# A change to a kernel

A Trainium2 kernel in raw Bass. Each change is traced through the code before it is run; then its result is given, and at the end why.

## The inputs

From the reference program:

~~~python
D_MODEL = 2048
BATCH = 1
SEQ = 512
DEPTH = 1
HEAD_DIM = 128
MIX_W = D_MODEL
RET_HEADS = (MIX_W // 2) // HEAD_DIM
RET_W = RET_HEADS * HEAD_DIM
RET_CHUNK = 128
DSA_HEADS = (MIX_W // 2) // HEAD_DIM
DSA_KV_HEADS = 2
DSA_W = DSA_HEADS * HEAD_DIM
DSA_KV_W = DSA_KV_HEADS * HEAD_DIM
IDX_HEADS = 16
IDX_DIM = 64
TOPK_MAX = 256
Q_BLOCK = 128
D_FF = 4 * D_MODEL
N_MOD = 6
IN_SPLITS = (RET_W, RET_W, RET_W, RET_W,
             DSA_W, DSA_KV_W, DSA_KV_W,
             IDX_HEADS * IDX_DIM, IDX_DIM, IDX_HEADS)
IN_WIDTH = sum(IN_SPLITS)
EPS = 1e-6
kernel_name = "hybrid_retention_dsa_adaln_block"
_drawn_inputs = setup_inputs
def setup_inputs(seed: int = 0) -> dict:
    key = jax.random.key(seed)
    ks = jax.random.split(key, 16)
    nrm = jax.random.normal
    f32 = jnp.float32
    return {
        "x": nrm(ks[0], (BATCH, SEQ, D_MODEL), f32),
        "c": nrm(ks[1], (BATCH, D_MODEL), f32),
        "w_ada": nrm(ks[2], (DEPTH, D_MODEL, N_MOD * D_MODEL), f32) * (0.5 * D_MODEL ** -0.5),
        "b_ada": nrm(ks[3], (DEPTH, N_MOD * D_MODEL), f32) * 0.01,
        "norm1_g": 1.0 + 0.02 * nrm(ks[4], (DEPTH, D_MODEL), f32),
        "norm2_g": 1.0 + 0.02 * nrm(ks[5], (DEPTH, D_MODEL), f32),
        "w_in": nrm(ks[6], (DEPTH, D_MODEL, IN_WIDTH), f32) * (D_MODEL ** -0.5),
        "ret_beta": 1.0 + 0.02 * nrm(ks[7], (DEPTH, RET_W), f32),
        "q_norm_g": 1.0 + 0.02 * nrm(ks[8], (DEPTH, HEAD_DIM), f32),
        "k_norm_g": 1.0 + 0.02 * nrm(ks[9], (DEPTH, HEAD_DIM), f32),
        "idx_k_norm_g": 1.0 + 0.02 * nrm(ks[10], (DEPTH, IDX_DIM), f32),
        "dsa_beta": 1.0 + 0.02 * nrm(ks[11], (DEPTH, DSA_W), f32),
        "w_out": nrm(ks[12], (DEPTH, MIX_W, D_MODEL), f32) * (MIX_W ** -0.5),
        "w_mlp1": nrm(ks[13], (DEPTH, D_MODEL, D_FF), f32) * (D_MODEL ** -0.5),
        "w_mlp2": nrm(ks[14], (DEPTH, D_FF, D_MODEL), f32) * (D_FF ** -0.5),
    }
def setup_inputs(seed=0):
    import zlib
    import numpy as np
    out = dict(_drawn_inputs(seed))
    spreads = {}
    factors = {'b_ada': 3.281,
     'norm1_g': 8.0,
     'norm2_g': 21.226,
     'ret_beta': 36.558,
     'q_norm_g': 8.0,
     'k_norm_g': 8.0,
     'idx_k_norm_g': 8.0,
     'dsa_beta': 25.912}
    for name, (base, spread) in spreads.items():
        noise = np.random.default_rng([zlib.crc32(name.encode()), seed]).standard_normal(out[name].shape)
        drawn = base * np.exp(spread * noise) if base else spread * noise
        out[name] = __import__('jax').numpy.asarray(drawn.astype(out[name].dtype))
    for name, factor in factors.items():
        out[name] = (out[name] * factor).astype(out[name].dtype)
    return out
~~~

## The kernel

This version passes the check below. Parts that the changes do not touch are left out, as marked.

~~~python
import math
import numpy as np
import concourse.bass as bass
from concourse import mybir
F32 = mybir.dt.float32
F32R = mybir.dt.float32r
ALU = mybir.AluOpType
ACT = mybir.ActivationFunctionType
P = 128
L = 512
D = 2048
NB = L // P
KT = D // P
FF = 4 * D
# ... lines 15 to 19 left out
TOPK = L // 4
# ... lines 21 to 26 left out
COL_IQ = COL_DK + 2 * KV * P
# ... lines 28 to 32 left out
C_ID, C_CAUSAL, C_NEG, C_ONES, C_COS, C_SIN, C_QDEC, C_KDEC, C_END = (
    0, 128, 256, 384, 512, 768, 1024, 1056, 1088)
U_SMALL, U_IQ, U_LOOP, PER_G = 4, 5, 7, 10
IQ_EARLY = 3
# ... lines 37 to 40 left out
U_WO = U_LOOP + KV * PER_G
U_MLP = U_WO + 8
# ... lines 43 to 45 left out
Q_LOOP, Q_WO, Q_MLP = 4 * U_LOOP, 4 * U_WO, 4 * U_MLP
PER_GQ = 4 * PER_G
LOGITS_AT = (20, 24, 28, 32)
TURNS_AT = (23, 27, 30, 35)
OUTS_AT = (24, 28, 31, 36)
Q_TURN_AT = 11
Q_TOPK = 30
# ... lines 53 to 62 stand in the diff
    eng.wait_ge(sem, value)
class Steps:
    def __init__(self, eng, sem):
        self.eng, self.sem, self.n = eng, sem, 0
    def step(self, ins):
        ins.then_inc(self.sem, 1)
        self.n += 1
    def link(self, ins):
        self.step(ins)
        self.eng.wait_ge(self.sem, self.n)
    def wait(self):
        self.eng.wait_ge(self.sem, self.n)
def build(nc, x, vecs, b_ada, consts, w_ada, w_in, w_out, w_mlp1, w_mlp2, out):
    base = 16512
    def at(name, offset, shape, dt=F32):
        return nc.alloc_sbuf_tensor_at(name, shape, dt, offset=base + offset)
    h = at("h", 0, [P, KT, 2, L], F32R)
# ... lines 80 to 82 left out
    XR = 131072
    resid = at("resid", XR, [P, KT, L])
    iqT = at("iqT", XR, [P, 8, L])
    y_raw = at("y_raw", XR, [P, HEADS, L])
    kT = at("kT", XR + 16384, [P, KV, L])
    v_nat = at("v_nat", XR + 20480, [P, NB, KV * P])
    qT = at("qT", XR + 24576, [P, PER_KV, L])
    RB = XR + 32768
# ... lines 91 to 100 left out
    csilu = small("csilu", 2, KT)
# ... lines 102 to 105 left out
    m8 = small("m8", 8)
    bn6 = small("bn6", NB, 6)
# ... lines 108 to 115 stand in the diff
    nat = at("nat", RC + 22528, [P, NB, L])
    prob = at("prob", RC + 22528, [P, 1280])
    k_nat = at("k_nat", RC + 22528, [P, NB, KV * P])
    ik_nat = at("ik_nat", RC + 26624, [P, NB, IDX_DIM])
    ik2 = at("ik2", RC + 27648, [P, NB, 2, IDX_DIM])
    ikT = at("ikT", RC + 30720, [P, L])
    v_cur = at("v_cur", RC + 32768, [P, NB, P])
    rstd1 = at("rstd1", RC + 32768, [P, L])
    x_junk = at("x_junk", RC + 12288, [P, D])
    rows = at("rows", RC + 20480, [P, 2, P])
    rot = at("rot", RC + 34816, [P, 2, 256])
    junk = at("junk", RC + 34816, [P, L])
    shift_part = at("shift_part", RC + 34816, [P, L])
    c_wide = at("c_wide", RC + 2048, [P, KT, 32])
    stage = at("stage", RC + 36864, [P, 2, L])
    tmp1 = at("tmp1", RC + 36864, [P, 2, L])
    diag1 = at("diag1", RC + 36864, [P, NB, P])
    x_nat = at("x_nat", 65536 + 16384, [P, 2, D])
    first = [at("ada_first0", 12 * 4096, [P, 2048]), at("ada_first1", 14 * 4096, [P, 2048]),
             at("ada_first2", RC + 4096, [P, 2048]), at("ada_first3", RC + 22528, [P, 2048])]
    ret = at("ret", RC, [P, 3, 4, NB, P])
    qkT = at("qkT", RC + 24576, [P, 2, L])
    innerT = at("innerT", RC + 28672, [P, L])
    state = at("state", RC + 30720, [P, 3, P])
    z = at("z", RC + 32768, [P, NB, P])
    gate_e = [at("gate_e0", RC + 34816, [P, L]), at("gate_e1", RC + 38912, [P, L])]
    ss = at("ss", RC, [P, L])
    diag2 = at("diag2", RC + 2048, [P, NB, P])
    mid = at("mid", RC, [P, 8, 2, L], F32R)
    relu = at("relu", RC + 32768, [P, 2, L])
    out_nat = at("out_nat", RC + 32768, [P, 2, L])
    sq = at("sq", RC + 36864, [P, 2, L])
    pj = nc.alloc_psum_tensor("pj", [P, 4, L], F32)
    pa = nc.alloc_psum_tensor("pa", [P, 4, L], F32)
    xT_dram = nc.dram_tensor("xT_dram", (P, KT, L), F32).ap()
    ret_dram = nc.dram_tensor("ret_dram", (4, L, HW), F32).ap()
    ident, causal = con[:, C_ID:C_ID + P], con[:, C_CAUSAL:C_CAUSAL + P]
    neg, ones = con[:, C_NEG:C_NEG + P], con[:, C_ONES:C_ONES + P]
    sem = nc.alloc_semaphore
    const_landed, rows_landed = sem("const_landed"), sem("rows_landed")
    x_landed = [sem("x_landed0"), sem("x_landed1")]
    first_landed = [sem(f"first_landed{i}") for i in range(4)]
    ada_landed = [sem("ada_landed0"), sem("ada_landed1")]
# ... lines 159 to 168 left out
    x_turned, x_taken = sem("x_turned"), sem("x_taken")
    x_squared = sem("x_squared")
# ... lines 171 to 180 stand in the diff
    k_ready, k_turned, kT_ready = sem("k_ready"), sem("k_turned"), sem("kT_ready")
    iq_ready, idx_done, idx_taken = sem("iq_ready"), sem("idx_done"), sem("idx_taken")
# ... lines 183 to 204 left out
    ada_v = w_ada.rearrange("(k p) n -> p k n", p=P)
    def unit_source(u):
# ... lines 207 to 210 left out
        if u < U_LOOP:
            k, col = 8 * (u - U_IQ), COL_IQ + IQ_EARLY * P
        elif u < U_WO:
            g, m = divmod(u - U_LOOP, PER_G)
            first_col = {GR_DQ: COL_DQ, GR_RG: COL_RG, GR_RQ: COL_RQ, GR_RK: COL_RK, GR_RV: COL_RV}[m // 2]
            k, col = 8 * (m % 2), first_col + 512 * g
        else:
            half_, v = divmod(u - U_WO, 4)
            return w_out_v[:, 8 * (1 - half_):8 * (2 - half_), 512 * v:512 * v + 512]
        return w_in_v[:, k:k + 8, col:col + 512]
# ... lines 221 to 238 left out
    MASK_AT = [0, 128, 384, 768]
    SCORE_AT = [0, 0, 256, 640]
    LOGIT_AT = [(0, 0), (1, 0), (0, 128), (2, 0)]
    TURN_AT = [(0, 0), (1, 0), (2, 0), (1, 384)]
    PT_AT = [0, 512, 896, 1152]
    TURN_ORDER = (0, 1, 3, 2)
    ITEMS = [(i, 2 * t + m) for part in range(2) for i in (1, 2, 3)
             for t in IQ_ORDER[4 * part:4 * part + 4] for m in range(2)]
    def items_at(q):
# ... lines 248 to 268 stand in the diff
                sp.dma_start(ret_dram[gr - 1, P * tb:P * tb + P, 512 * g:512 * g + 512],
                             stage[:, use % 2, :]).then_inc(ret_stored[use % 2], 16)
            def store_nat(kind, g, taken, count):
                sp.wait_ge(taken, count)
                sp.dma_start(ret_dram[kind, :, 512 * g:512 * g + 512].rearrange("(b p) n -> p b n", p=P),
                             nat[:]).then_inc(nat_stored, 16)
            def load_head(k):
# ... lines 276 to 282 stand in the diff
                    sp.wait_ge(ret_stored[s], 64 * (g + 1))
                sp.wait_ge(nat_stored, 32 * (g + 1))
                for kind in range(4):
                    sp.dma_start(ret[:, k % 3, kind], ret_dram[kind, :, P * k:P * k + P]
                                 .rearrange("(b p) d -> p b d", p=P)).then_inc(ret_landed[k % 3], 16)
            def slot(q):
                if Q_LOOP <= q < Q_WO:
                    g, r = divmod(q - Q_LOOP, PER_GQ)
                    if r == 15:
                        store_nat(0, g, proj_free, 8 + 16 * g + 8)
                    if r in (23, 31):
                        for tb in range(NB):
# ... lines 295 to 302 stand in the diff
                        load_head(k)
                    sp.wait_ge(yd_ready, HEADS)
                    sp.wait_ge(xT_stored, 16)
                    sp.dma_start(resid[:], xT_dram).then_inc(resid_landed, 16)
                for k in {U_WO: (3,), U_WO + 1: (4, 5), U_WO + 2: (6, 7)}.get(u, ()):
                    load_head(k)
            def load_unit(u):
                need(sp, lo_done, 4 * (u - 1))
                rows, width = (4, EARLY) if u < U_SMALL else (KT, LATE) if u == U_SMALL else (8, 512)
# ... lines 312 to 319 stand in the diff
            sp.dma_start(con[:], consts).then_inc(const_landed, 16)
            for s in range(2):
                sp.dma_start(x_nat[:, s, :], x[P * s:P * s + P, :]).then_inc(x_landed[s], 16)
            for t in range(4):
                first_piece(0, t)
            for s in range(2):
                sp.wait_ge(x_turned, 4 * s + 4)
                sp.wait_ge(x_squared, s + 1)
                sp.dma_start(x_nat[:, s, :], x[P * (s + 2):P * (s + 3), :]).then_inc(x_landed[s], 16)
# ... lines 329 to 331 left out
            for cc in range(1, 4):
                for t in range(8):
                    if t == 4:
                        if cc == 1:
                            sp.wait_ge(x_turned, 16)
                            sp.wait_ge(x_squared, 4)
# ... lines 338 to 343 stand in the diff
                load_unit(u)
                for q in range(4 * (u - 2), 4 * (u - 1)):
                    slot(q)
                after_unit(u - 2)
            with sp.Fori(0, STEPS) as c:
                for m in range(PER_C):
                    u = U_MLP + m
                    sp.wait_ge(lo_done, 4 * (u - 1) + 4 * PER_C * c)
                    if m < 4:
                        a, hf = divmod(m, 2)
                        src = w1_v[:, 8 * hf:8 * hf + 8, bass.ds(1024 * c + 512 * a, 512)]
                    else:
                        src = w2_v[:, bass.ds(8 * c, 8), 512 * (m - 4):512 * (m - 3)]
                    sp.dma_start(raw[:, u % 2, :].rearrange("p (k n) -> p k n", k=8),
                                 src).then_inc(raw_landed[u % 2], 16)
        @block.scalar
        def _(act):
            def split_hi(u, j, trip=0):
                need(act, chunk_used, 4 * (u - 1) + j + 1 + 4 * PER_C * trip)
# ... lines 363 to 372 stand in the diff
                               bias=mod[:, kt:kt + 1]).then_inc(h_hi, 1)
            def softmax_exp(hd):
                act.wait_ge(logits_ready, hd + 1)
                for i in range(NB):
                    at_ = MASK_AT[i]
                    act.activation(prob[:, at_:at_ + span(i)], prob[:, at_:at_ + span(i)], ACT.Exp,
                                   bias=mx[:, 4 + i:5 + i], accum_out=sums[:, i:i + 1]).then_inc(exp_done, 1)
            def take_pT(hd):
                for kb in TURN_ORDER:
                    (bank, col), width = TURN_AT[kb], L - P * kb
                    act.wait_ge(p_turned, 3 * hd + bank + 1)
                    act.activation(pT[:, PT_AT[kb]:PT_AT[kb] + width], pa[:, bank, col:col + width],
                                   ACT.Copy).then_inc(pT_ready, 1)
            def take_iq(tile, place, bank, q):
# ... lines 387 to 390 left out
                act.activation(iqT[:, tile, :], bank, ACT.Copy).then_inc(iq_ready, 1)
            def take_group(g, group, done):
                for tb in range(NB):
                    if tb < 3:
                        act.wait_ge(proj_done, 3 * (1 + group + 5 * g) + tb + 1)
                    else:
                        act.wait_ge(chunk_used, Q_LOOP + PER_GQ * g + 8 * group + 8)
                    if tb == 0 and group == 0:
                        need(act, nat_stored, 32 * g)
# ... lines 400 to 404 left out
                    act.activation(nat[:, tb, :], pj[:, tb, :], ACT.Copy).then_inc(done, 1)
            def before_split(q):
                if Q_LOOP <= q < Q_WO:
                    g, r = divmod(q - Q_LOOP, PER_GQ)
                    if r in (7, 15):
# ... lines 410 to 421 stand in the diff
                act.activation(gate_e[k % 2][:], ret[:, k % 3, 0].rearrange("p b d -> p (b d)"), ACT.Exp,
                               scale=-1.0).then_inc(rg_exp, 1)
            def index_relu(n):
                i, hh = ITEMS[n]
                act.wait_ge(idx_done, n + 1)
# ... lines 427 to 435 stand in the diff
                if q == Q_IQ - 1:
                    take_iq(IQ_ORDER[3], 3, pa[:, 3, :], q)
                if Q_IQ + 4 <= q < Q_LOOP:
# ... lines 439 to 442 left out
                if Q_LOOP <= q < Q_WO:
                    g, r = divmod(q - Q_LOOP, PER_GQ)
                    if r in LOGITS_AT:
# ... lines 446 to 454 stand in the diff
                    for t in range(HEADS):
                        act.activation(h[:, 8 + t, HI, :], y_raw[:, t, :], ACT.Copy).then_inc(yd_hi, 1)
# ... lines 457 to 459 left out
                if Q_WO <= q < Q_WO + 16 and q % 2 == 0:
                    for b in range(2):
                        act.wait_ge(qk_turned, q - Q_WO + b + 1)
                        act.activation(qkT[:, b, :], pa[:, b, :], ACT.Copy).then_inc(qkT_ready, 1)
# ... lines 464 to 467 left out
            def retention_hi(k):
                act.wait_ge(z_turned, k + 1)
                act.activation(h[:, k, HI, :], pa[:, 0, :], ACT.Copy,
                               scale=vec[:, V_RB + k:V_RB + k + 1]).then_inc(yr_hi, 1)
# ... lines 472 to 474 left out
            act.activation(csilu[:, 1, :], vec[:, V_C:V_C + KT], ACT.Exp, scale=-1.0).then_inc(silu_exp, 1)
            for tb in range(NB):
                act.wait_ge(x_landed[tb % 2], 16 * (tb // 2 + 1))
                need(act, x_squared, tb)
                act.activation(x_junk[:], x_nat[:, tb % 2, :], ACT.Square,
                               accum_out=ms[:, tb:tb + 1]).then_inc(x_squared, 1)
                for q in range(4):
                    act.wait_ge(x_turned, 4 * tb + q + 1)
                    act.activation(resid[:, 4 * q:4 * q + 4, P * tb:P * tb + P],
# ... lines 484 to 496 stand in the diff
                slot(q - 4)
            for j in range(4):
# ... lines 499 to 503 left out
            def relu_tile(n, c):
                a, j = divmod(n, 4)
# ... lines 506 to 511 left out
            def mid_high(n, c):
                act.wait_ge(sq_ready, 8 * c + n + 1)
                act.activation(mid[:, n, HI, :], sq[:, n % 2, :], ACT.Copy).then_inc(mid_hi, 1)
            def output(t):
                act.wait_ge(out_turned, t + 1)
                need(act, out_stored[t % 2], 16 * (t // 2))
                act.activation(out_nat[:, t % 2, :], (pa if t // 4 % 2 else pj)[:, t % 4, :],
                               ACT.Copy).then_inc(out_ready, 1)
# ... lines 520 to 544 left out
        def _(pool):
# ... lines 546 to 549 left out
            powers = [0]
            def root(dst, src, width):
# ... lines 552 to 570 stand in the diff
                    root(ms[:, 0:NB], ms[:, 0:NB], NB)
                if Q_LOOP <= q < Q_WO and (q - Q_LOOP) % PER_GQ == 8:
# ... lines 573 to 593 left out
        def _(dve):
            own = Steps(dve, dve_step)
            dve.memset(half[:], -0.5).then_inc(half_set, 1)
            own.step(dve.memset(c_wide[:], 0.0))
# ... lines 598 to 602 left out
            own.link(dve.tensor_scalar(csilu[:, 1, :], csilu[:, 1, :], 1.0, None, ALU.add))
            own.link(dve.reciprocal(csilu[:, 1, :], csilu[:, 1, :]))
            dve.tensor_tensor(csilu[:, 0, :], csilu[:, 1, :], vec[:, V_C:V_C + KT], ALU.mult).then_inc(silu_ready, 1)
            dve.wait_ge(silu_ready, 1)
            own.wait()
            dve.tensor_copy(c_wide[:, :, 0], csilu[:, 0, :]).then_inc(c_wide_ready, 1)
            def take_mod(n):
                col = 2 * KT + 4 * n
                dve.wait_ge(mod_summed, 4 + n + 1)
                dve.tensor_tensor(mod[:, col:col + 4], pa[:, 3, 0:4], bias_cols[:, col:col + 4],
                                  ALU.add).then_inc(mod_taken, 1)
            def take_first_mods(cc):
                dve.wait_ge(mod_summed, cc + 1)
                for sec in range(2):
# ... lines 617 to 641 stand in the diff
                    dve.tensor_scalar(diag[:, tb, :], ident, stat[:, tb:tb + 1], None, ALU.mult).then_inc(diag_ready, 1)
            def fold(kt0, which, scale_col, norm_row, count):
                own.link(dve.scalar_tensor_tensor(gain[:, which, kt0:kt0 + count],
                                                  mod[:, scale_col + kt0:scale_col + kt0 + count], 1.0,
                                                  vec[:, norm_row + kt0:norm_row + kt0 + count], ALU.add, ALU.mult))
            def modulate(kt, which, src, rstd, tmp, shift_col, ready, hi_sem, done, go):
                if go == 0:
                    need(dve, done, kt - 1)
                    dve.scalar_tensor_tensor(tmp[:, kt % 2, :], src[:, kt, :], gain[:, which, kt:kt + 1], rstd,
                                             ALU.mult, ALU.mult).then_inc(ready, 1)
                else:
                    dve.wait_ge(hi_sem, kt + 1)
# ... lines 654 to 661 stand in the diff
                take_first_mods(cc)
                dve.wait_ge(mod_taken, 2 * cc + 2)
# ... lines 664 to 680 left out
            def mean_square(src, n, width):
                places = L // width
                for i in range(n):
                    if i % places == 0:
                        own.wait()
                    at_ = width * (i % places)
                    own.step(dve.tensor_tensor_reduce(junk[:, at_:at_ + width], src(i), src(i), 1.0, 0.0, ALU.mult, ALU.add,
                                                      ms[:, i:i + 1]))
                own.wait()
                dve.tensor_scalar(ms[:, 0:n], ms[:, 0:n], 1.0 / width, EPS, ALU.mult, ALU.add).then_inc(ms_ready, 1)
            def take_small():
                for tb in range(NB):
                    dve.wait_ge(chunk_used, 4 * U_SMALL + 4)
                    own.step(dve.tensor_copy(ik_nat[:, tb, :], pj[:, tb, 0:IDX_DIM]))
                    dve.tensor_scalar(w_idx[:, tb, :], pj[:, tb, IDX_DIM:SMALL], (IDX_HEADS * IDX_DIM) ** -0.5, None,
                                      ALU.mult).then_inc(proj_free, 1)
                own.wait()
# ... lines 698 to 705 left out
            def take_kv():
# ... lines 707 to 711 left out
                own.wait()
# ... lines 713 to 726 left out
            def index_item(n):
                i, hh = ITEMS[n]
                dst = score[:, SCORE_AT[i]:SCORE_AT[i] + span(i)]
                src, w_col = stage[:, n % 2, 0:span(i)], w_idx[:, i, hh:hh + 1]
                dve.wait_ge(idx_taken, n + 1)
                if hh == 0:
                    dve.tensor_scalar(dst, src, w_col, None, ALU.mult).then_inc(idx_added, 1)
                else:
                    dve.wait_ge(idx_added, n)
                    dve.scalar_tensor_tensor(dst, src, w_col, dst, ALU.mult, ALU.add).then_inc(idx_added, 1)
# ... lines 737 to 761 left out
            def take_rotated(g, gr):
                dec = C_QDEC if gr == GR_RQ else C_KDEC
                for tb in range(NB):
# ... lines 765 to 772 left out
                    need(dve, ret_stored[use % 2], 16 * (use // 2))
                    own.step(dve.tensor_tensor(s3[:, :, :, 0], x3[:, :, :, 0], cos, ALU.mult))
                    own.step(dve.tensor_tensor(s3[:, :, :, 1], x3[:, :, :, 0], sin, ALU.mult))
                    own.step(dve.tensor_tensor(r0, x3[:, :, :, 1], sin, ALU.mult))
                    dve.tensor_tensor(r1, x3[:, :, :, 1], cos, ALU.mult).then_inc(proj_free, 1)
                    own.wait()
                    own.step(dve.tensor_tensor(s3[:, :, :, 0], s3[:, :, :, 0], r0, ALU.subtract))
                    dve.wait_ge(proj_free, 8 + 16 * g + 4 * gr + tb + 1)
                    own.link(dve.tensor_tensor(s3[:, :, :, 1], s3[:, :, :, 1], r1, ALU.add))
# ... lines 782 to 784 left out
            def masked_logits(hd):
                for i in (0, 2, 1, 3):
                    bank, col = LOGIT_AT[i]
                    dve.wait_ge(logits_done, 3 * hd + bank + 1)
                    own.step(dve.tensor_tensor_reduce(
                        prob[:, MASK_AT[i]:MASK_AT[i] + span(i)], pa[:, bank, col:col + span(i)],
                        masks[:, MASK_AT[i]:MASK_AT[i] + span(i)], 1.0, -3.0e38, ALU.add, ALU.max, mx[:, i:i + 1]))
                own.wait()
# ... lines 793 to 798 left out
                    dve.tensor_scalar(p_i, p_i, sums[:, 4 + i:5 + i], None, ALU.mult).then_inc(p_ready, 1)
            def take_y(hd):
# ... lines 801 to 820 stand in the diff
                    take_kv()
                if q == Q_SMALL + 1:
# ... lines 823 to 826 left out
                    take_small()
                if q == Q_IQ + 1:
# ... lines 829 to 837 stand in the diff
                    g, r = divmod(q - Q_LOOP, PER_GQ)
                    if r == 7:
# ... lines 840 to 844 left out
                    if r == 18:
                        own.step(dve.tensor_copy(v_cur[:], v_nat[:, :, P * g:P * g + P]))
                        if g == 0:
                            own.step(dve.tensor_copy(masks[:, 0:P], neg))
                        own.wait()
                    if r in (23, 31):
                        take_rotated(g, GR_RQ if r == 23 else GR_RK)
                    if r in OUTS_AT:
                        take_y(4 * g + OUTS_AT.index(r))
                    if r in LOGITS_AT:
                        masked_logits(4 * g + LOGITS_AT.index(r))
                    if r - 1 in LOGITS_AT:
                        normalise(4 * g + LOGITS_AT.index(r - 1))
                if Q_TOPK <= q < Q_TOPK + len(ROUNDS):
# ... lines 859 to 868 stand in the diff
                dve.tensor_tensor(h[:, 8 + t, LO, :], y_raw[:, t, :], h[:, 8 + t, HI, :].bitcast(F32),
                                  ALU.subtract).then_inc(yd_ready, 1)
            def add_out(v, last):
# ... lines 872 to 877 left out
                dve.scalar_tensor_tensor(resid[:, t, :], pj[:, t % 4, :], mod[:, 2 * KT + t:2 * KT + t + 1],
                                         resid[:, t, :], ALU.mult, ALU.add).then_inc(added, 1)
                if last:
# ... lines 881 to 883 left out
                    else:
                        own.link(dve.tensor_tensor(sq[:, 0, :], resid[:, t, :], resid[:, t, :], ALU.mult))
                        if t < KT - 1:
                            own.link(dve.tensor_tensor(ss[:], ss[:], sq[:, 0, :], ALU.add))
                        else:
                            dve.tensor_tensor(ss[:], ss[:], sq[:, 0, :], ALU.add).then_inc(ss_ready, 1)
# ... lines 890 to 897 left out
            def ret_norm(k):
                dve.wait_ge(o_done, k + 1)
                for n in range(NB):
                    own.step(dve.bn_stats(bn6[:, n, :], pa[:, 3, P * n:P * n + P]))
                own.wait()
                for n in range(NB):
                    own.step(dve.bn_aggr(bn2[:, n, :], bn6[:, n, :]))
                own.wait()
                dve.tensor_scalar(ms[:, 0:NB], bn2[:, :, 1], EPS, None, ALU.add).then_inc(ms_ready, 1)
                dve.wait_ge(rstd_ready, 6 + k)
                for n in range(NB):
                    own.step(dve.tensor_scalar(z[:, n, :], pa[:, 3, P * n:P * n + P], bn2[:, n, 0:1], ms[:, n:n + 1],
                                               ALU.subtract, ALU.mult))
                own.wait()
# ... lines 912 to 942 left out
            dve.tensor_scalar(ms[:, 0:NB], pa[:, 2, 0:NB], 1.0 / D, EPS, ALU.mult, ALU.add).then_inc(ms_ready, 1)
# ... lines 944 to 950 left out
            def mlp_step(c, last):
# ... lines 952 to 964 left out
                for t in range(KT):
                    v, j = divmod(t, 4)
                    dve.wait_ge(chunk_used, 4 * (U_MLP + 4 + v) + j + 1 + 32 * c)
                    dve.scalar_tensor_tensor(resid[:, t, :], (pa if v % 2 else pj)[:, j, :],
                                             mod[:, 5 * KT + t:5 * KT + t + 1], resid[:, t, :], ALU.mult,
                                             ALU.add).then_inc(added, 1)
# ... lines 971 to 973 left out
        def _(pe):
            def product(dst, lhs, rhs, start, stop):
                for n, (a, b) in enumerate(PASSES):
                    last = pe.matmul(dst, lhs[a], rhs[b], start=start and n == 0, stop=stop and n == 2)
                return last
            def turn(dst, src):
                return pe.transpose(dst, src, ident)
            def tokens_chunk(u, j, k0, is_first, is_last, freed, count):
                pe.wait_ge(lo_done, 4 * u + j + 1)
                for tb in range(NB):
                    if is_first and j == 0 and freed is not None:
                        pe.wait_ge(freed, count + tb + 1)
# ... lines 986 to 994 left out
            def features_chunk(q, src, k0, bank, start, stop, ready=None, count=0, trip=0):
                j = q % 4
                pe.wait_ge(lo_done, q + 1 + 32 * trip)
                for kk in range(8):
                    if ready is not None:
                        pe.wait_ge(ready, count + kk + 1)
                    last = product(bank, [w[:, j, P * kk:P * kk + P] for w in (w_hi, w_lo)],
                                   [src[:, k0 + kk, s, :] for s in (HI, LO)], start and kk == 0, stop and kk == 7)
# ... lines 1003 to 1008 left out
            for tb in range(NB):
                pe.wait_ge(x_landed[tb % 2], 16 * (tb // 2 + 1))
                for q in range(4):
                    need(pe, x_taken, 4 * tb + q - 3)
# ... lines 1013 to 1015 left out
            def spread(diag, count):
                pe.wait_ge(diag_ready, count)
                for tb in range(NB):
                    last = pe.matmul(pa[:, 2, P * tb:P * tb + P], ones, diag[:, tb, :], start=True, stop=True)
# ... lines 1020 to 1044 stand in the diff
                last.then_inc(mod_summed, 1)
            def early_chunk(kt):
                j = kt % 4
# ... lines 1048 to 1056 left out
                    last = product(pa[:, t, :], [w_hi[:, j, cols], w_lo[:, j, cols]],
                                   [h[:, kt, s, :] for s in (HI, LO)], kt == 0, kt == KT - 1)
                last.then_inc(chunk_used, 1)
# ... lines 1060 to 1070 stand in the diff
            for j in range(4):
                pe.wait_ge(lo_done, Q_SMALL + j + 1)
                if j == 0:
                    pe.wait_ge(mod_taken, 8)
# ... lines 1075 to 1088 left out
                if j == 2:
                    pe.wait_ge(k_ready, 8)
                    pe.wait_ge(iq_ready, IQ_EARLY)
                    for g in range(KV):
# ... lines 1093 to 1108 stand in the diff
            def index_item(n):
                i, hh = ITEMS[n]
                rows = slice(IDX_DIM * (hh % 2), IDX_DIM * (hh % 2) + IDX_DIM)
                if n == 0:
                    pe.wait_ge(ikT_ready, 1)
# ... lines 1114 to 1119 stand in the diff
                          start=True, stop=True).then_inc(idx_done, 1)
                done["items"] += 1
            for q in range(Q_IQ, Q_LOOP):
                hf, j = divmod(q - Q_IQ, 4)
# ... lines 1124 to 1126 left out
                if q == Q_IQ + 2:
                    pe.wait_ge(ik_ready, 8)
                    for tb in range(NB):
                        last = turn(pa[:, 0, P * tb:P * tb + P], ik2[:, tb].rearrange("p a b -> p (a b)"))
# ... lines 1131 to 1136 stand in the diff
                pe.wait_ge(q_ready, 4 * g + 4)
                bank3_free()
# ... lines 1139 to 1142 left out
                done["turns"] += 4
            def head_logits(hd):
                g, j = divmod(hd, PER_KV)
                pe.wait_ge(qT_ready, 4 * g + 4)
                need(pe, pT_ready, 4 * hd)
                for i in (0, 2, 1, 3):
                    bank, col = LOGIT_AT[i]
                    last = pe.matmul(pa[:, bank, col:col + span(i)], qT[:, j, P * i:P * i + P], kT[:, g, 0:span(i)],
# ... lines 1151 to 1153 left out
            def p_transposes(hd):
                pe.wait_ge(p_ready, 4 * hd + 4)
                need(pe, logits_ready, hd + 1)
                for kb in TURN_ORDER:
                    bank, col = TURN_AT[kb]
                    for i in range(kb, NB):
                        at_ = MASK_AT[i] + P * kb
                        last = turn(pa[:, bank, col + P * (i - kb):col + P * (i - kb + 1)], prob[:, at_:at_ + P])
                    if kb != 1:
                        last.then_inc(p_turned, 1)
            def head_out(hd):
                bank3_free()
                for kb in range(NB):
                    pe.wait_ge(pT_ready, 4 * hd + (1, 2, 4, 4)[kb])
                    width = L - P * kb
# ... lines 1169 to 1171 left out
                done["heads"] += 1
            for q in range(Q_LOOP, Q_WO):
                g, r = divmod(q - Q_LOOP, PER_GQ)
                group, hf = r // 8, r % 8 // 4
                if group == 0:
                    freed, count = (v_taken, 4 * g - 4) if g else (iq_ready, 4)
                else:
                    freed, count = proj_free, 8 + 16 * g + 4 * (group - 1)
                tokens_chunk(q // 4, q % 4, 8 * hf, hf == 0, hf == 1, freed, count)
# ... lines 1181 to 1184 left out
                if r in TURNS_AT:
                    p_transposes(4 * g + TURNS_AT.index(r))
                if r in OUTS_AT:
# ... lines 1188 to 1193 stand in the diff
                pe.wait_ge(ret_landed[k % 3], 64 * (k // 3 + 1))
                bank3_free()
                need(pe, yr_ready, k - 1)
                need(pe, state_ready, k)
                for b, kind in enumerate((1, 2)):
# ... lines 1199 to 1206 left out
            def ret_inner(k):
                pe.wait_ge(qkT_ready, 2 * k + 2)
                need(pe, z_ready, k)
# ... lines 1210 to 1229 left out
            for r in range(32):
                half_, t = divmod(r, KT)
# ... lines 1232 to 1237 left out
                if r < 16:
                    k, odd = divmod(r, 2)
# ... lines 1240 to 1335 left out
~~~

## The check

Each version is built for the chip and then run in the instruction-level simulator with its race detector on. The run must end, and the outputs must be finite and agree with the reference within bounds. A version can fail by a data race, a semaphore race, a deadlock, NaN or inf, wrong values, a read of memory that it has not written, or a refusal by the build. The simulator fills memory that was never written with NaN and refuses most reads of bytes that still belong to an earlier tile.

## Change 1, to the kernel above

~~~diff
--- before.py
+++ after.py
@@ -53,10 +53,13 @@
 ROUNDS = (2, 2, 2, 2, 3, 4, 3, 3, 2, 3, 3, 3, 3, 3, 3, 3, 4)
 Q_INDEX = 24
 INDEX_ITEMS = (6, 6, 6, 6, 4, 4, 4, 4, 4, 4)
-Q_ADA = 17
+Q_ADA = 20
 ADA_FREE = [q for q in range(Q_ADA, Q_WO) if q < Q_LOOP or (q - Q_LOOP) % PER_GQ not in (23, 24, 31, 32)]
-ADA_ACCS = 16
-ADA_SLOTS = [ADA_FREE[5 * n:5 * n + 5] for n in range(ADA_ACCS)]
+ADA_SUMS = 16
+ADA_SLOTS = [ADA_FREE[5 * n:5 * n + 5] for n in range(ADA_SUMS)]
+ADA_PIECES = 4 * ADA_SUMS
+ADA_AT = [q for slots in ADA_SLOTS for q in slots[:4]]
+ADA_PAIR = range(17, 56, 2)
 def need(eng, sem, value):
     if isinstance(value, int) and value <= 0:
         return
@@ -108,8 +111,8 @@
     bn2 = small("bn2", NB, 2)
     w_idx = small("w_idx", NB, IDX_HEADS)
     RC = RB + 4352 + 2048
-    acc = at("acc", RC, [P, 2, L])
-    ada = at("ada", RC + 4096, [P, 2, 1024])
+    part_rows = at("part_rows", RC, [P, L])
+    ada_rows = [at("ada_rows0", RC + 4096, [P, 4, 512]), at("ada_rows1", XR + 8192, [P, 4, 512])]
     score = at("score", RC + 12288, [P, 1280])
     pT = at("pT", RC + 12288, [P, 1280])
     masks = at("masks", RC + 17408, [P, 1280])
@@ -171,10 +174,8 @@
     diag_ready, rstd_spread = sem("diag_ready"), sem("rstd_spread")
     ms_ready, rstd_ready = sem("ms_ready"), sem("rstd_ready")
     c_wide_ready = sem("c_wide_ready")
-    scale_used, shift_used = sem("scale_used"), sem("shift_used")
-    shift_taken = sem("shift_taken")
-    ada_scaled = sem("ada_scaled")
-    ada_used = [sem("ada_used_vector"), sem("ada_used_gpsimd")]
+    first_used, first_taken = sem("first_used"), sem("first_taken")
+    ada_used, ada_added = sem("ada_used"), sem("ada_added")
     mod_summed, mod_taken = sem("mod_summed"), sem("mod_taken")
     t_ready, h_hi, h_ready = sem("t_ready"), sem("h_hi"), sem("h_ready")
     ik_ready, ik_turned, ikT_ready = sem("ik_ready"), sem("ik_turned"), sem("ikT_ready")
@@ -248,21 +249,30 @@
         m = q - Q_INDEX
         return range(sum(INDEX_ITEMS[:m]), sum(INDEX_ITEMS[:m + 1])) if 0 <= m < len(INDEX_ITEMS) else ()
     def ada_pieces_at(q):
-        return [(n, 2 * slots.index(q) + e) for n, slots in enumerate(ADA_SLOTS) if q in slots[:4] for e in range(2)]
+        return [n for n, at_ in enumerate(ADA_AT) if at_ == q]
     def ada_sum_at(q):
         return [n for n, slots in enumerate(ADA_SLOTS) if q == slots[4]]
+    def ada_place(n):
+        b = int(n in ADA_PAIR)
+        before = [m for m in range(n) if int(m in ADA_PAIR) == b]
+        return b, len(before), before[-1] + 1 if before else 0
+    ADA_AFTER = {}
+    for n in range(1, ADA_PIECES):
+        after = max(ada_place(n)[2] - 1, 15 if n >= ADA_PAIR[0] else 0)
+        ADA_AFTER.setdefault(after, []).append(n)
     block = nc.Block()
     with block:
         @block.sync
         def _(sp):
-            def ada_piece(n, k):
-                piece, col = 8 * n + k, 2 * D + 512 * n
-                if piece == 0:
-                    sp.wait_ge(scale_used, 16)
-                for used in ada_used:
-                    need(sp, used, piece - 1)
-                sp.dma_start(ada[:, piece % 2, :].rearrange("p (k n) -> p k n", k=2),
-                             ada_v[:, 2 * k:2 * k + 2, col:col + 512]).then_inc(ada_landed[piece % 2], 16)
+            def ada_piece(n):
+                (sec, k), (b, _, freed) = divmod(n, 4), ada_place(n)
+                if n == 0:
+                    sp.wait_ge(first_used, 32)
+                if b and not freed:
+                    sp.wait_ge(idx_done, len(ITEMS))
+                need(sp, ada_used, freed)
+                col = 2 * D + 512 * sec
+                sp.dma_start(ada_rows[b][:], ada_v[:, 4 * k:4 * k + 4, col:col + 512]).then_inc(ada_landed[b], 16)
             def store(g, gr, tb):
                 use = 8 * g + 4 * (gr - GR_RQ) + tb
                 sp.wait_ge(stage_ready, use + 1)
@@ -276,7 +286,7 @@
                 g = k // 4
                 if k < 3:
                     sp.wait_ge(y_ready, HEADS)
-                    sp.wait_ge(mod_taken, 8 + ADA_ACCS)
+                    sp.wait_ge(mod_taken, 8 + ADA_SUMS)
                 else:
                     sp.wait_ge(z_ready, k - 2)
                 for s in range(2):
@@ -295,8 +305,9 @@
                             store(g, GR_RQ if r == 23 else GR_RK, tb)
                     if r == 39:
                         store_nat(3, g, v_taken, 4 * g + 4)
-                for n, k in ada_pieces_at(q + 1):
-                    ada_piece(n, k)
+                for m in ada_pieces_at(q):
+                    for n in ADA_AFTER.get(m, ()):
+                        ada_piece(n)
             def after_unit(u):
                 if u == U_WO - 1:
                     for k in range(3):
@@ -312,8 +323,8 @@
                 dst = raw[:, u % 2, 0:rows * width].rearrange("p (k n) -> p k n", k=rows)
                 sp.dma_start(dst, unit_source(u)).then_inc(raw_landed[u % 2], 16)
             def first_piece(cc, t):
-                s, sec = divmod(t, 2)
-                need(sp, shift_used if sec else scale_used, 4 * cc + s - 1)
+                sec, s = divmod(t, 4)
+                need(sp, first_used, 8 * cc + t - 3)
                 col = D * (1 - sec) + 512 * cc
                 sp.dma_start(first[t % 4][:].rearrange("p (k n) -> p k n", k=4),
                              ada_v[:, 4 * s:4 * s + 4, col:col + 512]).then_inc(first_landed[t % 4], 16)
@@ -338,6 +349,7 @@
                         load_unit(cc)
                     first_piece(cc, t)
             load_unit(U_SMALL)
+            ada_piece(0)
             sp.wait_ge(x_taken, 16)
             sp.dma_start(xT_dram, resid[:]).then_inc(xT_stored, 16)
             for u in range(U_IQ, U_MLP):
@@ -363,10 +375,10 @@
                 if j == 0:
                     act.wait_ge(raw_landed[u % 2], 16 * (u // 2 + 1) + 16 * (PER_C // 2) * trip)
                 act.activation(split_chunk(w_hi, u, j), raw_chunk(u, j), ACT.Copy).then_inc(hi_done, 1)
-            def take_shift(cc):
-                act.wait_ge(shift_used, 4 * cc + 4)
+            def take_first(cc, sec):
+                act.wait_ge(first_used, 8 * cc + 4 * sec + 4)
                 need(act, mod_summed, cc)
-                act.activation(shift_part[:], pa[:, 3, :], ACT.Copy).then_inc(shift_taken, 1)
+                act.activation((shift_part if sec else part_rows)[:], pa[:, 3, :], ACT.Copy).then_inc(first_taken, 1)
             def h_high(kt):
                 act.wait_ge(t_ready, kt + 1)
                 act.activation(h[:, kt, HI, :], tmp1[:, kt % 2, :], ACT.Identity,
@@ -410,12 +422,6 @@
                         take_group(g, r // 8, proj_free)
                     if r == 39:
                         take_group(g, 4, v_taken)
-            def scale_ada(n, k):
-                piece = 8 * n + k
-                act.wait_ge(ada_landed[piece % 2], 16 * (piece // 2 + 1))
-                tile = ada[:, piece % 2, 512:1024]
-                act.activation(tile, tile, ACT.Copy,
-                               scale=csilu[:, 0, 2 * k + 1:2 * k + 2]).then_inc(ada_scaled, 1)
             def gate_exp(k):
                 act.wait_ge(ret_landed[k % 3], 64 * (k // 3 + 1))
                 need(act, z_ready, k - 1)
@@ -427,9 +433,6 @@
                 need(act, idx_added, n - 1)
                 act.activation(stage[:, n % 2, 0:span(i)], pa[:, n % 4, 0:span(i)], ACT.Relu).then_inc(idx_taken, 1)
             def slot(q):
-                if q < Q_TOPK:
-                    for n, k in ada_pieces_at(q):
-                        scale_ada(n, k)
                 if q == Q_SMALL - 1:
                     for t in range(IQ_EARLY):
                         take_iq(t, t, pa[:, t, :], q)
@@ -446,9 +449,6 @@
                         softmax_exp(4 * g + LOGITS_AT.index(r))
                     if r in TURNS_AT:
                         take_pT(4 * g + TURNS_AT.index(r))
-                if q >= Q_TOPK:
-                    for n, k in ada_pieces_at(q):
-                        scale_ada(n, k)
                 if q == Q_WO - 1:
                     act.wait_ge(chunk_used, Q_WO)
                     act.wait_ge(y_ready, HEADS)
@@ -484,13 +484,18 @@
                                    pj[:, q, :].rearrange("p (k t) -> p k t", k=4), ACT.Copy).then_inc(x_taken, 1)
             for cc in range(4):
                 if cc == 0:
-                    take_shift(0)
+                    for sec in range(2):
+                        take_first(0, sec)
                 for j in range(4):
-                    if cc > 0 and j == 3:
-                        take_shift(cc)
+                    if cc > 0 and j % 2 == 0:
+                        take_first(cc, j // 2)
                     split_hi(cc, j)
-                for m in range(4):
-                    h_high(4 * cc + m)
+                    if cc > 0 and j == 2:
+                        for m in range(4):
+                            h_high(4 * cc + m)
+                if cc == 0:
+                    for m in range(4):
+                        h_high(m)
             for q in range(Q_SMALL, Q_MLP):
                 before_split(q - 4)
                 split_hi(q // 4, q % 4)
@@ -552,19 +557,7 @@
                 powers[0] += 1
                 pool.wait_ge(ms_ready, powers[0])
                 pool.tensor_tensor(dst, src, half[:, 0:1].to_broadcast([P, width]), ALU.pow).then_inc(rstd_ready, 1)
-            def ada_piece(n, k):
-                piece = 8 * n + k
-                pool.wait_ge(ada_scaled, piece + 1)
-                src = ada[:, piece % 2, 512:1024]
-                if k == 0:
-                    need(pool, mod_summed, 4 + n)
-                    pool.tensor_copy(acc[:, 1, :], src).then_inc(ada_used[1], 1)
-                else:
-                    pool.wait_ge(ada_used[1], piece)
-                    pool.tensor_tensor(acc[:, 1, :], acc[:, 1, :], src, ALU.add).then_inc(ada_used[1], 1)
             def slot(q):
-                for n, k in ada_pieces_at(q):
-                    ada_piece(n, k)
                 if q == Q_SMALL:
                     root(ms[:, 0:8], ms[:, 0:8], 8)
                 if q == Q_IQ:
@@ -617,25 +610,6 @@
                     col = KT * (1 - sec) + 4 * cc
                     dve.tensor_tensor(mod[:, col:col + 4], pa[:, 3, 4 * sec:4 * sec + 4], bias_cols[:, col:col + 4],
                                       ALU.add).then_inc(mod_taken, 1)
-            def scale_piece(cc, s):
-                n = 4 * cc + s
-                src = first[2 * (n % 2)]
-                dve.wait_ge(first_landed[2 * (n % 2)], 16 * (n // 2 + 1))
-                for i in range(4):
-                    dst, c_col = acc[:, 0, :], csilu[:, 0, 4 * s + i:4 * s + i + 1]
-                    if s == 0 and i == 0:
-                        last = dve.tensor_scalar(dst, src[:, 0:512], c_col, None, ALU.mult)
-                    else:
-                        if i == 0:
-                            dve.wait_ge(scale_used, n)
-                        else:
-                            own.wait()
-                        last = dve.scalar_tensor_tensor(dst, src[:, 512 * i:512 * i + 512], c_col, dst, ALU.mult,
-                                                        ALU.add)
-                    if i < 3:
-                        own.step(last)
-                    else:
-                        last.then_inc(scale_used, 1)
             def spread(stat, diag, ready_count):
                 dve.wait_ge(rstd_ready, ready_count)
                 for tb in range(NB):
@@ -654,8 +628,6 @@
                     dve.scalar_tensor_tensor(h[:, kt, LO, :], tmp[:, kt % 2, :], mod[:, shift_col + kt:shift_col + kt + 1],
                                              h[:, kt, HI, :].bitcast(F32), ALU.add, ALU.subtract).then_inc(done, 1)
             for cc in range(4):
-                for s in range(4):
-                    scale_piece(cc, s)
                 if cc == 0:
                     dve.wait_ge(x_squared, NB)
                     dve.tensor_scalar(ms[:, 0:NB], ms[:, 0:NB], 1.0 / D, EPS, ALU.mult, ALU.add).then_inc(ms_ready, 1)
@@ -801,20 +773,18 @@
                 dve.wait_ge(pv_done, hd + 1)
                 dve.tensor_scalar(y_raw[:, hd, :], pa[:, 3, :], vec[:, V_DB + hd:V_DB + hd + 1], None,
                                   ALU.mult).then_inc(y_ready, 1)
-            def later_piece(n, k):
-                piece = 8 * n + k
-                dve.wait_ge(ada_landed[piece % 2], 16 * (piece // 2 + 1))
-                src, c_col = ada[:, piece % 2, 0:512], csilu[:, 0, 2 * k:2 * k + 1]
-                if k == 0:
-                    dve.tensor_scalar(acc[:, 0, :], src, c_col, None, ALU.mult).then_inc(ada_used[0], 1)
+            def ada_add(n):
+                dve.wait_ge(ada_used, n + 1)
+                if n % 4 == 0:
+                    need(dve, mod_summed, 4 + n // 4)
+                    dve.tensor_copy(part_rows[:], pa[:, 3, :]).then_inc(ada_added, 1)
                 else:
-                    dve.wait_ge(ada_used[0], piece)
-                    dve.scalar_tensor_tensor(acc[:, 0, :], src, c_col, acc[:, 0, :], ALU.mult,
-                                             ALU.add).then_inc(ada_used[0], 1)
-            def pieces_first(q):
-                return q < Q_TOPK or (q - Q_LOOP) % PER_GQ in (7, 9, 10, 11)
+                    dve.wait_ge(ada_added, n)
+                    dve.tensor_tensor(part_rows[:], pa[:, 3, :], part_rows[:], ALU.add).then_inc(ada_added, 1)
             rounds_done = 0
             for q in range(Q_WO):
+                for n in ada_pieces_at(q - 1):
+                    ada_add(n)
                 for n in ada_sum_at(q - 1):
                     take_mod(n)
                 if q == Q_SMALL - 1:
@@ -829,9 +799,6 @@
                     scale_small()
                 if q == Q_IQ + 2:
                     take_ikT()
-                if pieces_first(q):
-                    for n, k in ada_pieces_at(q):
-                        later_piece(n, k)
                 for n in items_at(q):
                     index_item(n)
                 if q >= Q_LOOP:
@@ -859,10 +826,8 @@
                     for _ in range(ROUNDS[q - Q_TOPK]):
                         topk_round(rounds_done)
                         rounds_done += 1
-                if not pieces_first(q):
-                    for n, k in ada_pieces_at(q):
-                        later_piece(n, k)
-            dve.wait_ge(mod_taken, 8 + ADA_ACCS)
+            take_mod(ADA_SUMS - 1)
+            dve.wait_ge(mod_taken, 8 + ADA_SUMS)
             fold(0, 1, 4 * KT, V_N2, KT)
             for t in range(HEADS):
                 dve.wait_ge(yd_hi, t + 1)
@@ -1020,25 +985,26 @@
                 last.then_inc(rstd_spread, 1)
             def sum_mod():
                 for m in range(4):
-                    for e in range(2):
-                        last = pe.matmul(pa[:, 3, m:m + 1], acc[:, e, P * m:P * m + P], ones[:, 0:1],
-                                         start=e == 0, stop=e == 1)
+                    last = pe.matmul(pa[:, 3, m:m + 1], part_rows[:, P * m:P * m + P], ones[:, 0:1], start=True, stop=True)
                 last.then_inc(mod_summed, 1)
-            def shift_rows(cc, s):
-                n = 4 * cc + s
-                pe.wait_ge(first_landed[1 + 2 * (n % 2)], 16 * (n // 2 + 1))
-                if n == 0:
+            def silu_rows(src, s, start, stop):
+                for i in range(4):
+                    last = pe.matmul(pa[32 * i:32 * i + 32, 3, :], c_wide[:, 4 * s + i, :], src[i], start=start, stop=stop)
+                return last
+            def first_rows(cc, t):
+                sec, s = divmod(t, 4)
+                pe.wait_ge(first_landed[t % 4], 16 * (2 * cc + sec + 1))
+                if cc == 0 and t == 0:
                     pe.wait_ge(c_wide_ready, 1)
                 if s == 0:
-                    need(pe, mod_taken, 2 * cc)
-                for i in range(4):
-                    last = pe.matmul(pa[32 * i:32 * i + 32, 3, :], c_wide[:, 4 * s + i, :],
-                                     first[1 + 2 * (n % 2)][:, 512 * i:512 * i + 512], start=s == 0, stop=s == 3)
-                last.then_inc(shift_used, 1)
+                    need(pe, first_taken, 2 * cc + sec)
+                    if sec == 0:
+                        need(pe, mod_taken, 2 * cc)
+                silu_rows([first[t % 4][:, 512 * i:512 * i + 512] for i in range(4)], s, s == 0,
+                          s == 3).then_inc(first_used, 1)
             def sum_first(cc):
-                pe.wait_ge(scale_used, 4 * cc + 4)
-                pe.wait_ge(shift_taken, cc + 1)
-                for sec, part in enumerate((acc[:, 0], shift_part[:])):
+                pe.wait_ge(first_taken, 2 * cc + 2)
+                for sec, part in enumerate((part_rows, shift_part)):
                     for m in range(4):
                         last = pe.matmul(pa[:, 3, 4 * sec + m:4 * sec + m + 1], part[:, P * m:P * m + P], ones[:, 0:1],
                                          start=True, stop=True)
@@ -1060,11 +1026,12 @@
             for cc in range(5):
                 for s in range(4):
                     if cc < 4:
-                        shift_rows(cc, s)
+                        for t in ((0, 1, 2, 3), (4, 5), (6, 7), ())[s]:
+                            first_rows(cc, t)
+                        if s == 3:
+                            sum_first(cc)
                     if cc > 0:
                         early_chunk(4 * (cc - 1) + s)
-                if cc < 4:
-                    sum_first(cc)
                 if cc == 0:
                     spread(diag1, NB)
                     pe.wait_ge(x_taken, 16)
@@ -1093,16 +1060,21 @@
                         for tb in range(NB):
                             last = turn(pa[:, 1 + g, P * tb:P * tb + P], k_nat[:, tb, P * g:P * g + P])
                         last.then_inc(k_turned, 1)
-            done = {"items": 0, "mods": 8, "heads": 0, "turns": 0}
+            done = {"items": 0, "mods": 8, "heads": 0, "turns": 0, "pieces": 0}
             def bank3_free():
                 pe.wait_ge(iq_ready, 4)
                 need(pe, idx_taken, done["items"])
                 pe.wait_ge(mod_taken, done["mods"])
                 need(pe, y_ready, done["heads"])
                 need(pe, qT_ready, done["turns"])
+                need(pe, ada_added, done["pieces"])
+            def ada_group(n):
+                b, uses, _ = ada_place(n)
+                pe.wait_ge(ada_landed[b], 16 * uses + 16)
+                bank3_free()
+                silu_rows([ada_rows[b][:, i, :] for i in range(4)], n % 4, True, True).then_inc(ada_used, 1)
+                done["pieces"] += 1
             def later_mod(n):
-                for used in ada_used:
-                    pe.wait_ge(used, 8 * n + 8)
                 bank3_free()
                 sum_mod()
                 done["mods"] += 1
@@ -1114,6 +1086,7 @@
                     pe.wait_ge(kT_ready, KV)
                 if n % 4 == 3:
                     pe.wait_ge(mod_taken, done["mods"])
+                    need(pe, ada_added, done["pieces"])
                 need(pe, idx_taken, n - 3)
                 pe.wait_ge(iq_ready, 4 if n < 24 else 8)
                 pe.matmul(pa[:, n % 4, 0:span(i)], iqT[rows, hh // 2, P * i:P * i + P], ikT[rows, 0:span(i)],
@@ -1131,6 +1104,8 @@
                     last.then_inc(ik_turned, 1)
                 for n in items_at(q):
                     index_item(n)
+                for n in ada_pieces_at(q):
+                    ada_group(n)
                 for n in ada_sum_at(q):
                     later_mod(n)
             def q_transposes(g):
@@ -1188,6 +1163,8 @@
                     head_out(4 * g + OUTS_AT.index(r))
                 if r in LOGITS_AT:
                     head_logits(4 * g + LOGITS_AT.index(r))
+                for n in ada_pieces_at(q):
+                    ada_group(n)
                 for n in ada_sum_at(q):
                     later_mod(n)
             def ret_turn(k):
~~~

### Trace

1. The diff in order.
- Constants: Q_ADA is 20, and ADA_SUMS, ADA_PIECES=64, ADA_AT and ADA_PAIR=range(17,56,2) are new.
- Buffers: `part_rows` (RC, 2048 B) replaces acc. `ada_rows` has one place at RC+4096 and one at XR+8192, 8192 B each.
- Semaphores: first_used, first_taken, ada_used and ada_added replace the scale, shift and ada_scaled family.
- Helpers: ada_place and ADA_AFTER.
- SP: ada_piece(n) moves 4 row blocks, first_piece uses the order (sec, s), and ada_piece(0) follows load_unit(U_SMALL).
- ACT: take_first(cc, sec), h_high moved to j==2, scale_ada removed.
- Pool: its adding pieces are removed.
- DVE: scale_piece and later_piece are removed. ada_add reads bank pa[:,3], and take_mod(15) is added after the loop.
- PE: silu_rows, first_rows, ada_group, and extra waits on ada_added.

2. Early section, SP against PE. first_piece(cc,t) writes slot t%4 after `need(sp, first_used, 8 * cc + t - 3)`. For cc=0, t=4 that is 1, the use of t=0. For cc=3, t=7 it is 28, the use of piece 27, the slot's previous user. PE waits `first_landed[t % 4]` at 16*(2cc+sec+1): 16 for the first use, 128 for the last. The counts agree.

3. Bank 3 in the early section. first_rows at s==0 waits first_taken 2cc+sec and, for sec 0, mod_taken 2cc. At cc=1 these are 2 and 2, so sum_first(0) and both takes are over. At sec 1 first_taken is 3, which is ACT's copy of section 0. Part_rows is rewritten by take_first(cc,0) only after `need(act, mod_summed, cc)`, so PE has read the previous sums. The four matmuls of one silu_rows write separate 32-partition quadrants, each with its own start. The Trainium skill's PSUM page makes the cleared region a bank times the quadrants written, so they do not clear one another.

4. Can ACT and PE lock at cc=1? ACT: take_first(1,0) needs first_used 12, given by PE at s=0 before early_chunk(0). split_hi(1,0) needs chunk_used 1, early_chunk(0). At j=2, first_used 16 comes at PE s=2, and split_hi(1,2) needs chunk_used 3, given by early_chunk(2). h_high(4..7) needs t_ready, hence mod_summed 2. PE issues sum_first(1) at s=3 ahead of early_chunk(3), needing first_taken 4, already given. No cycle shows; cc=3 repeats the counts with an offset.

5. Removed waits. The Pool and ACT scaling waits guarded acc and ada only, and both names are gone. c_wide (RC+2048, 2048 B) now stays live to piece 63. part_rows ends at RC+2048 and ada_rows0 begins at RC+4096, so neither touches it. Ret covers RC, but load_head waits mod_taken 24 for k<3. ADA_SLOTS[15][4] is 107, whose take_mod would fall at q=108; the new call after the loop covers it.

6. Slot table by hand. ADA_FREE is 20..50 (31 entries), 53..58 (6), 61..90 (30), 93..98 (6) and 101..107 (7): 80, exactly 16*5. Pieces 0..3 lie at 20..23, with sum 0 at 24. Pieces 16..19 lie at 40..43. Pieces 52..55 are entries 65..68: q=89, 90, 93, 94. Pieces 60..63 lie at 103..106.

7. ada_add chain. Piece 0: PE waits landed 16, bank3_free, then ada_used 1. DVE at q=21 waits 1 and copies after mod_summed 4. Piece 1 on PE waits ada_added 1. Piece 4 needs mod_summed 5, from sum 0 at q=24. Sum 0 waits ada_added 4, which DVE gives at the head of its q=24. DVE handles take_y of slot q before ada_add of slot q+1, so PE's y_ready wait is met. The last piece, q=106, is added at q=107. Bank 3 reads and writes alternate in order.

8. Buffer 0 reload. Piece 1 is issued in slot 20 after ada_used 1. Piece 16 has freed=16 and follows piece 15 (q=38). Piece 18 has freed=17. Each wait names the previous user of the same place, so the place is not overwritten by its own family.

9. Buffer 1, XR+8192 to XR+16384. This is iqT tiles 4..7 and also `y_raw = at("y_raw", XR, [P, HEADS, L])`, where a head is 2048 B, so heads 4..7. Does its start clash with iqT? Piece 17 waits `idx_done, len(ITEMS)` = 48, after the last index read of iqT. That closes the lower end.

10. Does its end clash with y_raw? take_y runs at r in OUTS_AT = (24,28,31,36). For g=1, r=24 is q=28+40+24=92, head 4. Its line `dve.tensor_scalar(y_raw[:, hd, :], pa[:, 3, :], ...)` writes XR+8192 to XR+10240, exactly ada_rows[1][:,0,:]. Buffer 1's last users are piece 53 (q=90) and piece 55 (q=94), since range(17,56,2) ends at 55.

11. Piece 53: DVE's ada_add(53) at q=91 waits ada_used 54 before take_y(4) at q=92. So PE's read of 53 precedes the write.

12. Piece 55: ada_place gives freed=54, so ADA_AFTER places it under 53, in SP slot 90. SP waits `ada_used` 54 and starts the DMA into XR+8192..16384. Nothing else is waited for: no y_ready, no pv_done. take_y(4) waits only `pv_done, hd + 1` = 5, given by PE's head_out(4) at q=92; PE does not wait for ada_landed of piece 55 until ada_group(55) at q=94. Hence the DMA write and the DVE write of the same 2048 B per partition have no direct wait between them either way.

13. Is a later order enough? At q=94 PE's bank3_free waits y_ready 5, so PE reads after both writes. If the DMA lands first, row block 0 of piece 55 is replaced by y of head 4, and mod is wrong. If the DMA lands last, y of head 4 is lost. Either outcome also damages values.

14. Remaining places: from piece 56 on only buffer 0 is used, so heads 5..7 (q=96, 99, 104) meet no further load. Operand rules: ada_rows and c_wide are SBUF F32 read by PE, and DVE's add takes one PSUM input.

15. Weighing: the early section and the bank-3 chain hold on the printed lines. The fault is piece 55 in the borrowed half of y_raw: a DMA write with no direct wait between it and DVE's take_y(4). The race detector should report it before any output comparison, so a data race is forecast.

Verdict before the run: it fails with a data race (chance of passing: 4 in 100).

### Result

The version read memory that it had not written, or went out of bounds.

~~~text
RuntimeError: Attempt to read data for sbuf tensor ada_rows1_75 (id: 32) accessed memory that's potentially conflicting with
  - y_raw_55 (line 81, 
~~~

## Trying a fix

Step 12 found this place: `ada_rows1_75` is the second place, read by PE for piece 55 at q=94, and `y_raw_55` is the tensor whose head 4 was written there at q=92. The message is cut after "line 81".

~~~diff
--- before.py
+++ after.py
@@ -60,5 +60,5 @@
 ADA_PIECES = 4 * ADA_SUMS
 ADA_AT = [q for slots in ADA_SLOTS for q in slots[:4]]
-ADA_PAIR = range(17, 56, 2)
+ADA_PAIR = range(17, 54, 2)
 def need(eng, sem, value):
     if isinstance(value, int) and value <= 0:
~~~

Piece 53 at q=90 becomes the last user of the borrowed place, and DVE waits for `ada_used` 54 before `take_y(4)`. Piece 55 moves to place 0, issued in slot 93 after `ada_used` 55; piece 56 follows in slot 94 after 56. PE's landed counts come from `ada_place`, so they follow. Pieces 1 to 15 already use this single-place pattern. What remains is a fault after q=94 that the stopped run never reached. Chance of passing: 88 in 100.

The patched version passed the check.

The run confirms that nothing else stops this program in the simulator once piece 55 leaves the borrowed place; the patched version was not run on a chip. The patch cures the fault and adds no wait of its own. The load of piece 55 is issued in slot 93 instead of slot 90, and that of piece 56 in slot 94 instead of slot 93. The other odd pieces from 17 to 53 keep the second place.

## Why change 1 failed

The rule that decides the case is the check's: the simulator refuses most reads of bytes that still belong to an earlier tile. PE's read of piece 55 always comes after head 4's write, because `bank3_free()` waits for `y_ready` 5. Only `silu_rows` reads `ada_rows`, and piece 55 is the only piece that the patch takes out of the second place, so the refused instruction is `silu_rows` for that piece. The y write likely came after the DMA's.

Before the change these bytes had no such tenant: the pieces streamed through `ada` at `RC + 4096`, away from `y_raw`. A chip would be harmed too. Row block 0 of piece 55 is replaced by y of head 4 before PE reads it, so mod is wrong.

The trace in hindsight. Steps 10 to 13 reached the place and PE's late read. Step 15 went wrong with "The race detector should report it before any output comparison, so a data race is forecast." It weighed the race report only against the output comparison and left out the refused read.

Step 13 already held one needed fact: `need(pe, y_ready, done["heads"])` with done["heads"]=5 places PE's read after the y write. A y write landing after the DMA then leads to the refusal that the check's text describes. So the refusal should have been weighed as the rival outcome.

The patched version, with one bound changed, bears out steps 10 and 11.

To carry over. When a streaming buffer borrows bytes from a tensor written later, find the last load into it and require that its read finishes before the first overlapping write. If the read comes after that write, weigh a refused read as well as a race.
